# A change to a kernel

A Trainium2 kernel in Tile. Each change is traced through the code before it is run; then its result is given, and at the end why.

## The inputs

From the reference program:

~~~python
D_MODEL = 2048
BATCH = 1
SEQ = 256
DEPTH = 2
CHUNK = 64
Q_BLOCK = 128
N_A = DEPTH // 2
N_B = DEPTH - N_A
RWKV_HEAD = 64
RWKV_HEADS = D_MODEL // RWKV_HEAD
DECAY_LORA = max(32, int(round(1.8 * D_MODEL ** 0.5 / 32)) * 32)
AAA_LORA = max(32, int(round(1.8 * D_MODEL ** 0.5 / 32)) * 32)
GN_EPS = 64e-5
DIFF_HEADS = D_MODEL // 256
DIFF_HEAD_DIM = D_MODEL // DIFF_HEADS // 2
SUBLN_EPS = 1e-5
DEEPNORM_ALPHA = (2.0 * DEPTH) ** 0.25
DEEPNORM_BETA = (8.0 * DEPTH) ** -0.25
LN_EPS = 1e-5
DEPTH_2 = 1
NSA_HEADS = 8
NSA_KV_GROUPS = 2
NSA_HG = NSA_HEADS // NSA_KV_GROUPS
NSA_DK = 128
NSA_WIDTH = NSA_HEADS * NSA_DK
KV_W = NSA_KV_GROUPS * NSA_DK
CMP_BLOCK = 32
CMP_STRIDE = 16
SEL_BLOCK = 64
SEL_TOPN = 16
WINDOW = 512
FORCE = 1e4
NEG = -1e30
RET_HEADS = 4
RET_DK = 256
RET_DV = 256
RET_WIDTH = RET_HEADS * RET_DV
RET_CHUNK = 128
ROPE_BASE = 10000.0
GN_EPS_2 = 1e-6
MIX_WIDTH = NSA_WIDTH + RET_WIDTH
T5_BUCKETS = 32
T5_MAX_DIST = 128
D_FF = 4 * D_MODEL
def setup_inputs(seed=0):
    out = dict(first_inputs(seed))
    for name, value in second_inputs(seed + 1).items():
        if name != "x":
            out[name + "_2"] = value
    return out
def setup_inputs(seed=0):
    import zlib
    import numpy as np
    out = dict(_drawn_inputs(seed))
    spreads = {}
    factors = {'a_mu_lora': 3.639,
     'a_w1': 8.0,
     'a_w2': 8.0,
     'a_k_k': 5.708,
     'a_k_a': 3.93,
     'a_gn_g': 4.117,
     'a_gn_b': 8.0,
     'b_lambda': 8.0,
     'b_subln_g': 5.415,
     'cmp_pe_k_2': 8.0,
     'cmp_b1_k_2': 51.568,
     'cmp_b1_v_2': 8.0}
    for name, (base, spread) in spreads.items():
        noise = np.random.default_rng([zlib.crc32(name.encode()), seed]).standard_normal(out[name].shape)
        drawn = base * np.exp(spread * noise) if base else spread * noise
        out[name] = __import__('jax').numpy.asarray(drawn.astype(out[name].dtype))
    for name, factor in factors.items():
        out[name] = (out[name] * factor).astype(out[name].dtype)
    return out
~~~

## The kernel

This version passes the check below. Parts that the changes do not touch are left out, as marked.

~~~python
import math
from contextlib import ExitStack
import numpy as np
import concourse.bass as bass
import concourse.tile as tile
from concourse import mybir
F32 = mybir.dt.float32
FR = mybir.dt.float32r
AF = mybir.ActivationFunctionType
OP = mybir.AluOpType
AX = mybir.AxisListType.X
PS = bass.MemoryType.PSUM
DRAM = bass.MemoryType.DRAM
D = 2048
T = 256
KT = 16
ALPHA = 4.0 ** 0.25
LN_EPS = 1e-5
GN_EPS = 64e-5
# ... lines 20 to 28 stand in the diff
    c = {}
    p = np.arange(128)
    c["ident"] = np.eye(128, dtype=np.float32)
    same = (p[:, None] // 64) == (p[None, :] // 64)
    incl = same & (p[:, None] <= p[None, :])
# ... lines 34 to 40 stand in the diff
    c["id16"] = np.broadcast_to(np.eye(16, dtype=np.float32).reshape(1, 256), (128, 256))
    k = np.arange(256)
    dist = []
    for tt, hi in ((0, 128), (1, 256)):
        q = tt * 128 + p
        d = np.abs(q[:, None] - k[None, :hi]).astype(np.float64)
        dist.append(np.where(k[None, :hi] // 64 <= q[:, None] // 64, d, 1e32))
    c["dist"] = np.concatenate(dist, 1).astype(np.float32)
    inv = 10000.0 ** (-np.arange(0, 256, 2, dtype=np.float64) / 256)
    inv = inv.astype(np.float32).astype(np.float64)
    ang = (np.arange(256, dtype=np.float64)[:, None] * inv[None, :]).astype(np.float32).astype(np.float64)
    c["cos"] = np.cos(ang).reshape(2, 128, 128).transpose(1, 0, 2).reshape(128, 256).astype(np.float32)
    c["sin"] = np.sin(ang).reshape(2, 128, 128).transpose(1, 0, 2).reshape(128, 256).astype(np.float32)
    dec_r = []
    for h in range(4):
        lg = math.log(1.0 - 2.0 ** (-5.0 - h))
        m, q = p[:, None].astype(np.float64), np.arange(256)[None, :]
        full = np.where(q >= m, np.exp(np.maximum(q - m, 0) * lg), 0.0) / 16.0
        dec_r.append(np.concatenate([full, full[:, :128]], 1))
    c["ret"] = np.concatenate(dec_r, 1).astype(np.float32)
    c["v31"] = (p >= 31).astype(np.float32)[:, None]
    off, parts = {}, []
    n = 0
    for name, a in c.items():
        off[name] = (n, a.shape[1])
        parts.append(a)
        n += a.shape[1]
    pack = np.ascontiguousarray(np.concatenate(parts, 1), dtype=np.float32)
    rel = 255 - np.arange(384)
    nn = np.maximum(rel, 0)
    nf = np.maximum(nn, 1).astype(np.float32)
    large = 16 + (np.log(nf / np.float32(16)) / np.float32(np.log(128 / 16)) * np.float32(16)).astype(np.int32)
    large = np.minimum(large, 31)
    bucket = np.where(nn < 16, nn, large)
    onehot = np.zeros((33, 384), np.float32)
# ... lines 76 to 78 left out
    return pack, off, onehot
_PACK, _OFF, _ONEHOT = const_tables()
def body(tc, I, out, dbg=None, stop=99):
    nc = tc.nc
    V, S, G, PE = nc.vector, nc.scalar, nc.gpsimd, nc.tensor
    dbg = dbg or {}
    with ExitStack() as ctx:
# ... lines 86 to 90 left out
        sm = ctx.enter_context(tc.tile_pool(name="sm", bufs=2))
# ... lines 92 to 94 left out
        def mbank(*dims):
            t = pm.tile([128, 512], F32, tag="m", name="m")
            if dims:
                n = int(np.prod(dims))
                names = "abcd"[:len(dims)]
                return t[:, :n].rearrange(
                    f"p ({' '.join(names)}) -> p {' '.join(names)}", **{k: v for k, v in zip(names, dims)})
            return t
# ... lines 103 to 105 left out
        def const(name, pool=cst, eng=None):
            o, n = _OFF[name]
            t = pool.tile([128, n], F32, tag="c_" + name, name="c_" + name)
            (eng or S).dma_start(t, I["consts"][:, o:o + n])
            return t
        def load(pool, name, src, shape, eng=None, **kw):
            t = pool.tile(shape, F32, tag=name, name=name, **kw)
            (eng or S).dma_start(t, src)
            return t
        def bc_rows(src, n):
            return bass.AP(tensor=src.tensor, offset=src.offset, ap=[[0, 128], [1, n]])
# ... lines 117 to 121 left out
        S.copy(warm, mhalf)
        lnc = cst.tile([128, 15, KT], F32, name="lnc")
        def rpow(dst, src, n):
            G.tensor_tensor(dst, src, mhalf.to_broadcast([128, n]), op=OP.pow)
        def transpose(dst, src, n=128):
            PE.transpose(dst, src, ident[:n, :n])
# ... lines 128 to 134 left out
        def split_from(hlx, g, ks, ts, src):
            h, l = hlx.h[g][:, ks, ts], hlx.l[g][:, ks, ts]
            S.copy(h, src)
            V.tensor_sub(l, src, h.bitcast(F32))
        def tok_to_hl(hlx, g, src, tts=(0, 1)):
            if hlx.h[g] is None:
                hlx.alloc(g)
            for tt in tts:
                p = mbank(4, 128)
                for i in range(4):
                    transpose(p[:, i], src[:, tt, 128 * i:128 * i + 128])
                split_from(hlx, g, slice(0, 4), slice(128 * tt, 128 * tt + 128), p)
# ... lines 147 to 156 left out
        def in_turn(gens):
            live, waiting = [], list(gens)
            while live or waiting:
                if waiting:
                    live.append(waiting.pop(0))
                live = [g for g in live if next(g, "end") is None]
                if live or waiting:
                    yield
# ... lines 165 to 167 left out
        def dense(hlx, w, n=512, ks=None, hook=None):
            acc = [pa.tile([128, 512], F32, tag="acc", name="acc") for _ in range(2)]
            ks = ks or list(range(KT))
            for q in range(0, len(ks), 2):
# ... lines 172 to 174 left out
                for i in range(2):
                    wh = hl.tile([128, 512], FR, tag="wh", name="wh")[:, :n]
                    wl = hl.tile([128, 512], FR, tag="wl", name="wl")[:, :n]
                    S.copy(wh, r[:, i])
                    V.tensor_sub(wl, r[:, i], wh.bitcast(F32))
                    k = ks[q + i]
                    g, kk = divmod(k, 4)
                    first, last = q + i == 0, q + i == len(ks) - 1
                    for tt in range(2):
                        sl = slice(128 * tt, 128 * tt + 128)
                        a, b = hlx.h[g][:, kk, sl], hlx.l[g][:, kk, sl]
                        o = acc[tt][:, :n]
                        PE.matmul(o, a, wh, start=first, stop=False)
                        PE.matmul(o, a, wl, start=False, stop=False)
                        PE.matmul(o, b, wh, start=False, stop=last)
# ... lines 190 to 193 left out
        def norm_between(hlo, w, evac, finish, hlx, src, gain, offset, w_next, wp):
            def tr(g, tt):
                def go(acc):
                    if hlx.h[g] is None:
                        hlx.alloc(g)
                    p = mbank(4, 128)
# ... lines 200 to 202 left out
                    for i in range(4):
                        c = slice(4 * g + i, 4 * g + i + 1)
                        if offset is None:
                            S.activation(y[:, i], p[:, i], AF.Copy, scale=gain[:, c])
                        else:
                            S.activation(y[:, i], p[:, i], AF.Identity, scale=gain[:, c], bias=offset[:, c])
                    split_from(hlx, g, slice(0, 4), slice(128 * tt, 128 * tt + 128), y)
# ... lines 210 to 224 left out
        def residual_ln(res_block, dst):
            stats = sm.tile([128, 2, 4, 6], F32, tag="st", name="st", bufs=1)
# ... lines 227 to 240 left out
        def gain_rows(dst, gain, offset, after=None):
            for j in range(4):
                for tt in range(2):
                    def piece(j=j, tt=tt):
                        d = dst[:, tt, 512 * j:512 * j + 512]
                        E = (G, V)[j % 2]
                        E.tensor_mul(d, d, gain[j])
                        E.tensor_add(d, d, offset[j])
                        if after:
                            after(tt, j)
                    side.append(piece)
# ... lines 252 to 261 left out
        def lag_block(hlx, w, store, hooks, place=0):
            lag = min(LAG, len(store) + 2)
            acc = [pa.tile([128, 512], F32, tag="acc", name="acc") for _ in range(2)]
            parts = {}
            def products(tt, k):
                g, kk = divmod(k, 4)
                sl = slice(128 * tt, 128 * tt + 128)
                a, b = hlx.h[g][:, kk, sl], hlx.l[g][:, kk, sl]
                wh, wl = parts[k]
                PE.matmul(acc[tt], a, wh, start=k == 0, stop=False)
                PE.matmul(acc[tt], a, wl, start=False, stop=False)
                PE.matmul(acc[tt], b, wh, start=False, stop=k == KT - 1)
            for step in range(KT + lag):
# ... lines 275 to 277 left out
                if step < KT:
# ... lines 279 to 288 left out
                    S.copy(wh, raw[:, step % 2])
                    V.tensor_sub(wl, raw[:, step % 2], wh.bitcast(F32))
                    parts[step] = wh, wl
                    products(0, step)
                if step >= lag:
                    products(1, step - lag)
# ... lines 295 to 301 left out
        with ExitStack() as actx:
            ap1 = actx.enter_context(tc.tile_pool(name="ap1", bufs=1))
            ap2 = actx.enter_context(tc.tile_pool(name="ap2", bufs=2))
# ... lines 305 to 307 left out
            for g in range(4):
                if g % 2 == 0:
                    x2g = ap1.tile([128, 2, 4, T], F32, tag=f"AT{g // 2}", name="xg")
                xg.append(x2g[:, g % 2])
# ... lines 312 to 318 left out
            for g in range(4):
                xx = ap2.tile([128, 4, T], F32, tag=("ZR", "KBt")[g // 2], name="xxg", bufs=(3, 2)[g // 2])
                xxg.append(xx)
                E = G if g else V
                for i in range(0, 4, 2):
                    E.tensor_sub(xx[:, i:i + 2, 1:], xg[g][:, i:i + 2, :T - 1], xg[g][:, i:i + 2, 1:])
                    E.tensor_scalar(xx[:, i:i + 2, 0:1], xg[g][:, i:i + 2, 0:1], -1.0, None, op0=OP.mult)
            turns = [0]
            def mix_place():
                turns[0] += 1
                tag = ("ms", "M", "Y", "sig", "Ei")[turns[0] % 5]
                return ap1.tile([128, 2, T], F32, tag=tag, name="ms")
            def mix(dst, x, xx, which, k):
                V.scalar_tensor_tensor(dst, xx, muP[:, which, k:k + 1], x, op0=OP.mult, op1=OP.add)
            def mix_pair(which, q):
                ms = mix_place()
                g, h = divmod(q, 2)
# ... lines 336 to 338 left out
            def mixed(which, ahead=8):
                hx = HL()
                def pair(q):
                    if q % 2 == 0:
                        hx.alloc(q // 2)
                    split_from(hx, q // 2, slice(2 * (q % 2), 2 * (q % 2) + 2), slice(0, T), mix_pair(which, q))
                left = list(range(ahead, 8))
# ... lines 346 to 353 left out
            def mixed_again(which):
                hx = HL()
                for q in range(8):
                    xt = ap2.tile([128, 2, T], F32, tag="k0", name="xt")
                    S.dma_start(xt, I["xT"][:, 2 * q:2 * q + 2])
                    xx = ap1.tile([128, 2, T], F32, tag="xx", name="xx")
# ... lines 360 to 363 left out
                    ms = ap1.tile([128, 2, T], F32, tag="ms", name="ms")
                    for i in range(2):
                        mix(ms[:, i], xt[:, i], xx[:, i], which, 2 * q + i)
                    split_from(hx, q // 2, slice(2 * (q % 2), 2 * (q % 2) + 2), slice(0, T), ms)
# ... lines 368 to 370 left out
            def r_block(j, hook=None):
                acc = dense(hx, I["w_r"][j], hook=hook)
                rT = ap1.tile([128, 4, T], F32, tag="E", name="rT")
                def turn(tt, e):
                    p = mbank(4, 128)
# ... lines 376 to 381 left out
                for tt in range(2):
                    e = ap2.tile([128, 512], F32, tag="k0", name="ev")
                    S.copy(e, acc[tt])
                    soon.append(lambda tt=tt, e=e: turn(tt, e))
            hw = ap1.tile([97, T], F32, name="hw")
            ha = ap1.tile([96, T], F32, name="ha")
            V.memset(hw[96:97], 1.0)
            pt = [mbank(256), mbank(256)]
            def low_rank(q, li):
                w1 = ap1.tile([128, 2, 128], F32, tag="pr", name="lw1")
                S.dma_start(w1, I[("w1", "a1")[li]][:, 2 * q:2 * q + 2])
                wp = ap1.tile([128, 2, 2, 128], FR, tag=("f", "tha")[li], name="lwp")
                S.copy(wp[:, 0], w1)
                V.tensor_sub(wp[:, 1], w1, wp[:, 0].bitcast(F32))
                ms = mix_pair(4 + li, q)
                mh = ap2.tile([128, 2, T], FR, tag="k1", name="mh")
                ml = ap2.tile([128, 2, T], FR, tag="yb", name="ml")
                S.copy(mh, ms)
                V.tensor_sub(ml, ms, mh.bitcast(F32))
                for i in range(2):
                    for n, (a, b) in enumerate(((0, mh), (0, ml), (1, mh))):
                        PE.matmul(pt[li], wp[:, a, i], b[:, i], start=q + i + n == 0, stop=q == 7 and i + n == 3)
            def low_rank_end():
                S.activation(hw[:96], pt[0][:96], AF.Tanh)
                S.copy(ha, pt[1][:96])
# ... lines 407 to 409 left out
            for q in range(8):
                for li in range(2):
                    side.append(lambda q=q, li=li: low_rank(q, li))
                    side.append(lambda: None)
            side.append(low_rank_end)
            for j in range(1, 4):
                r_block(j)
            a0h = ap1.tile([128, KT], F32, name="a0h")
            kah = ap1.tile([128, KT], F32, name="kah")
            kab = ap1.tile([128, KT], F32, name="kab")
# ... lines 420 to 422 left out
            rkm = ap1.tile([128, KT + 24, 2], F32, name="rkm")[:, :KT]
# ... lines 424 to 426 left out
            hx, _ = mixed(1)
            def k_block(j):
                acc = dense(hx, I["w_k"][j])
                kkb = ap1.tile([128, 512], F32, tag="xx", name="kkb")
                S.dma_start(kkb, bc_rows(I["k_k"][512 * j:512 * j + 512], 512))
                kT = ap1.tile([128, 4, T], F32, tag="E", name="kT")
                kkT = ap1.tile([128, 4, T], F32, tag="KB", name="kkT")
                def turn(tt, w, src, dst, cp):
                    p = mbank(4, 128)
# ... lines 436 to 441 left out
                for tt in range(2):
                    k0 = ap2.tile([128, 8, 64], F32, tag="k0", name="k0")
                    k1 = ap2.tile([128, 512], F32, tag="k1", name="k1")
                    k0f = k0.rearrange("p a n -> p (a n)")
                    V.tensor_mul(k0f, acc[tt], kkb)
                    S.copy(k1, acc[tt])
                    sq = ap1.tile([128, 8, 64], F32, tag="sq8", name="sq8")
                    S.activation(sq, k0, AF.Square)
                    ss = sm.tile([128, 8], F32, tag="ss", name="ss")
                    V.reduce_sum(ss, sq, axis=AX)
                    V.tensor_scalar(ss, ss, 1e-24, None, op0=OP.max)
                    rpow(ss, ss, 8)
                    G.tensor_mul(k0, k0, ss[:, :, None].to_broadcast([128, 8, 64]))
                    soon.append(lambda tt=tt, k1=k1: turn(tt, 1, k1, kT, S.copy))
                    later.append(lambda tt=tt, k0f=k0f: turn(tt, 2, k0f, kkT, V.tensor_copy))
                soon.extend(later)
            for j in range(4):
                k_block(j)
            hx, _ = mixed(2)
            vs = []
            def v_block(j, hook):
                acc = dense(hx, I["w_v"][j], hook=hook)
# ... lines 464 to 471 stand in the diff
            S.dma_start(trif, I["consts"][:, _OFF["tri"][0]:_OFF["mask_a"][0]])
            S.copy(tri, trif)
            d2s = [da.tile([2, 16, 4160], F32, name=f"d2_{i}") for i in range(2)]
            zt = ap1.tile([128, 1040], F32, tag="AT0", name="zt")
# ... lines 476 to 481 stand in the diff
                cols = slice(256 * gi, 256 * gi + 256)
                rkl = load(ap2, "rkl", rkd[gi // 2][:, :, u], [128, 3, 2, T], S)
                rj, kg, kkg = rkl[:, 0], rkl[:, 1], rkl[:, 2]
                w2 = load(ap2, "w2", I["w2"][:, :, cols], [97, 2, 256], S)
                zp = mbank(2, 256)
                for tt in range(2):
                    PE.matmul(zp[:, tt], hw[:, 128 * tt:128 * tt + 128], w2[:, 0], start=True, stop=True)
                sl = ap1.tile([128, 2, 256], FR, tag="tha", name="sl")
                sig = ap1.tile([128, 2, 256], F32, name="sig")
                S.activation(sig, zp, AF.Tanh, scale=0.5)
                V.tensor_scalar(sig, sig, 0.5, 0.5, op0=OP.mult, op1=OP.add)
                sh = ap1.tile([128, 2, 256], FR, tag="f", name="sh")
                S.copy(sh, sig)
                V.tensor_sub(sl, sig, sh.bitcast(F32))
                yield 0.9
                E = ap1.tile([128, 2, 2, 2, 128], F32, tag="E", name="E")
                Ei = ap1.tile([128, 2, 2, 128], F32, tag="Ei", name="Ei")
                dec = math.exp(-0.5)
                for ct in range(2):
                    ep = mbank(2, 2, 128)
                    for tt in range(2):
                        for i, part in enumerate((sh, sl)):
                            PE.matmul(ep[:, tt], part[:, tt, 128 * ct:128 * ct + 128], tri, start=i == 0, stop=i == 1)
                    S.activation(E[:, ct], ep, AF.Exp, scale=-dec)
                    S.activation(Ei[:, ct], ep[:, :, 0], AF.Exp, scale=dec)
                PC = sm.tile([128, 2, 4], F32, tag="PC", name="PC", bufs=4)
                V.tensor_copy(PC.rearrange("p c (t e) -> p c t e", t=2), E[:, :, :, 0, 63::64])
                yield 0.9
                zp = mbank(2, 256)
                tha = ap1.tile([128, 2, 256], F32, tag="tha", name="tha")
                f = ap1.tile([128, 2, 256], F32, tag="f", name="f")
                for ct in range(2):
                    PE.matmul(zp[:, ct], w2[:96, 1, 128 * ct:128 * ct + 128], ha, start=True, stop=True)
                for ct in range(2):
                    c = c0 + ct
                    S.activation(tha[:, ct], zp[:, ct], AF.Tanh, bias=a0h[:, c:c + 1], scale=0.5)
                    V.tensor_scalar(f[:, ct], tha[:, ct], kah[:, c:c + 1], kab[:, c:c + 1],
                                    op0=OP.mult, op1=OP.add)
                yield 0.9
                KB = ap1.tile([128, 2, 2, 4, 64], F32, tag="KB", name="KB")
                ZR = ap2.tile([128, 2, 2, 4, 64], F32, tag="ZR", name="ZR", bufs=3)
                q4 = lambda t: t.rearrange("p c t (e n) -> p (c t) e n", e=2)
                KBs = KB.rearrange("p c t s n -> p (c t) s n")
                ZRs = ZR.rearrange("p c t s n -> p (c t) s n")
                c4 = lambda t: t.rearrange("p c (t e n) -> p (c t) e n", t=2, e=2)
                kp = f
                V.tensor_mul(kp, kg, f)
                V.tensor_mul(KBs[:, :, 0::3], c4(kp), q4(Ei))
                ba = tha
                V.scalar_tensor_tensor(ba, tha, 1.0, kkg, op0=OP.add, op1=OP.mult)
# ... lines 532 to 552 stand in the diff
                        PE.matmul(bp[:, tt, 2 * ct:2 * ct + 2], rj[:, ct, 128 * tt:128 * tt + 128],
                                  rkm[:, 2 * gi + ct], start=True, stop=True)
                bon = sm.tile([128, 2, 4], F32, tag="bon", name="bon", bufs=4)
                V.tensor_copy(bon, bp)
                d1 = dr.tile([16, 4160], F32, tag="d1", name="d1")
                ATe = AT.rearrange("p a (t e) n -> p (a t) e n", e=2)
# ... lines 559 to 565 stand in the diff
                blk = [[1040, 64], [64, 16], [1, 16]]
                nc.sync.dma_start(A16, bass.AP(tensor=d1.tensor, offset=d1.offset, ap=blk))
                G.tensor_copy(X16[:, 0].rearrange("p a b -> p (a b)"), id16)
                for s in range(15):
                    n, w = 15 - s, s + 1
                    G.tensor_mul(pr[:, :n, :w], A16[:, s, s + 1:, None].to_broadcast([64, n, w]),
                                 X16[:, 0, s:s + 1, :w].to_broadcast([64, n, w]))
                    G.tensor_add(X16[:, 0, s + 1:, :w], X16[:, 0, s + 1:, :w], pr[:, :n, :w])
                G.tensor_copy(X16[:, 1], X16[:, 0].rearrange("p a b -> p b a"))
                d2 = d2s[gi % 2]
                for v in range(2):
                    G.dma_start(bass.AP(tensor=d2.tensor, offset=d2.offset + v * 66560, ap=blk), X16[:, v])
                W["p", gi] = dict(KB=KB, ZR=ZR, AT=AT, ATe=ATe, PC=PC, bon=bon, d2=d2)
                yield 0.1
            def wkv_products(gi, W, KB, ZR, AT, ATe, PC, bon, d2):
                KBt = ap2.tile([128, 2, 4, 128], F32, tag="KBt", name="KBt")
                for ct in range(2):
                    p = mbank(4, 128)
                    for i in range(4):
# ... lines 585 to 590 stand in the diff
                    nc.sync.dma_start(xd[B].rearrange("p v m t -> p (v m) t"),
                                bass.AP(tensor=d2.tensor, offset=d2.offset + 4160 * eo,
                                        ap=[[64, 64], [8320, 16], [1, 64]]))
                if gi == 0:
# ... lines 595 to 656 stand in the diff
                        for ct in range(2):
                            PE.matmul(sp[:, ct], KBt[:, ct, ci], VU[:, tt, eo, 2 * ct:2 * ct + 2],
                                      start=True, stop=True)
                        Sn = ap2.tile([128, 2, 128], F32, tag="St", name="St")
                        src = sp
                        if ci:
                            V.tensor_add(Sn, sp, St)
                            src = Sn
# ... lines 665 to 689 stand in the diff
                V.tensor_add(y8, y8, st[:, 0, :, None].to_broadcast([128, 8, 64]))
                V.tensor_scalar(st[:, 1], st[:, 1], 1.0 / 64, GN_EPS, op0=OP.mult, op1=OP.add)
                rpow(st[:, 1], st[:, 1], 8)
                E.tensor_mul(y8, y8, st[:, 1, :, None].to_broadcast([128, 8, 64]))
                gn = ap2.tile([128, 2, 256], F32, tag="k1", name="gn")
                G.dma_start(gn, bass.AP(tensor=I["gn"].tensor, offset=I["gn"].offset + 256 * gi,
                                        ap=[[0, 128], [D, 2], [1, 256]]))
                y2 = yb.rearrange("p t a n -> p t (a n)")
                E.tensor_mul(y2, y2, gn[:, 0:1].to_broadcast([128, 2, 256]))
                E.tensor_add(y2, y2, gn[:, 1:2].to_broadcast([128, 2, 256]))
                for tt in range(2):
                    V.tensor_mul(vg[:, tt], vg[:, tt], bon[:, tt, :, None].to_broadcast([128, 4, 64]))
                E.tensor_add(vo[:, :, cols], vo[:, :, cols], y2)
                yield 0.1
            def g_block(j, hook=None, before=None):
                acc = dense(hx, I["w_g"][j], hook=hook)
                before()
                for tt in range(2):
                    th = ap2.tile([128, 512], F32, tag="k0", name="th")
                    S.activation(th, acc[tt], AF.Tanh, scale=0.5)
                    V.scalar_tensor_tensor(th, th, 1.0, acc[tt], op0=OP.add, op1=OP.mult)
                    o = vo[:, tt, 512 * j:512 * j + 512]
                    V.scalar_tensor_tensor(o, o, 0.5, th, op0=OP.mult, op1=OP.mult)
            W = {}
            def begin(gi):
                return wkv_prepare(gi, W)
            def products(gi):
                yield from wkv_products(gi, W, **W.pop(("p", gi)))
            def run(gi):
                while len(vs) <= gi // 2:
                    yield None
                yield from wkv_run(gi, W, **W.pop(gi))
            def finish(gi):
                yield from wkv_finish(gi, **W.pop(("f", gi)))
                W["done"] = gi
# ... lines 725 to 730 stand in the diff
                    m = min(live, key=lambda x: (x[0], x[1]))
                    try:
                        w = next(m[2])
                        m[0] += (w or 0) / m[3]
                        yield w
                    except StopIteration:
                        live.remove(m)
# ... lines 738 to 751 stand in the diff
                yield from finish(7)
            steps = program()
            state = dict(spent=0.0, given=0.0)
            def step():
                try:
                    w = next(steps)
                    state["spent"] = max(state["spent"], state["given"]) if w is None else state["spent"] + w
                    return True
                except StopIteration:
                    return False
            def hook():
                state["given"] += PLAN / (8 * KT)
                while state["spent"] < state["given"] and step():
                    pass
            for j in range(4):
                v_block(j, hook)
            hx = mixed_again(3)
            def done_to(gi):
                while W.get("done", -1) < gi:
# ... lines 771 to 782 left out
        with tc.tile_pool(name="lna", bufs=2) as wp:
            def res_a(tt, j):
                xr = load(wp, "xr", I["x"][128 * tt:128 * tt + 128, 512 * j:512 * j + 512], [128, 512], G, bufs=4)
# ... lines 786 to 791 left out
        def silu_gate(o, acc, wp, scale=None, half=0.5):
            th = wp.tile([128, 512], F32, tag="th", name="th")
            S.activation(th, acc, AF.Tanh, scale=half)
            if scale is not None:
                z = wp.tile([128, 512], F32, tag="gz", name="gz")
                S.activation(z, acc, AF.Copy, scale=scale)
# ... lines 798 to 800 left out
        def block_T(dst, acc, wp, scale=None):
            def turn(tt, e):
                p = mbank(4, 128)
# ... lines 804 to 806 left out
            for tt in range(2):
                e = wp.tile([128, 512], F32, tag="ev", name="ev")
                if scale is None:
                    S.copy(e, acc[tt])
                else:
                    S.activation(e, acc[tt], AF.Copy, scale=scale[:, tt:tt + 1])
                soon.append(lambda tt=tt, e=e: turn(tt, e))
        x2 = x1
        hx2 = HL()
        yp_ = ctx.enter_context(tc.tile_pool(name="yp", bufs=1))
        with ExitStack() as bctx:
# ... lines 818 to 820 left out
            lamp = load(b1, "lamp", bc_rows(I["lam"], 512), [128, 512], G)
# ... lines 822 to 824 left out
            V.reduce_sum(lm[:, 0:2], lv[:, :, 0], axis=AX)
# ... lines 826 to 829 left out
            sub = load(b1, "sub", bc_rows(I["subln"], 256), [128, 256], G)
# ... lines 831 to 839 left out
            for j in range(4):
                acc = dense(hx1, I["w_vb"][j])
                for tt in range(2):
                    S.copy(vt[:, tt, 512 * j:512 * j + 512], acc[tt])
# ... lines 844 to 846 left out
            def diff_head(h, qT):
# ... lines 848 to 851 left out
                for tt in range(2):
                    nk = 128 * (tt + 1)
                    p = mbank(2, nk)
                    for m in range(2):
                        PE.matmul(p[:, m], qT[:, 2 * (h % 2) + m, 128 * tt:128 * tt + 128], kT[:, 2 * h + m, :nk],
                                  start=True, stop=True)
                    sb = b2.tile([128, 2, 256], F32, tag="sb", name="sb", bufs=4)[:, :, :nk]
                    V.scalar_tensor_tensor(sb, p, scale,
                                           bias[:, None, 128 * tt:128 * tt + nk].to_broadcast([128, 2, nk]),
                                           op0=OP.mult, op1=OP.add)
                    mx = sm.tile([128, 4], F32, tag="mx", name="mx")
                    sums = sm.tile([128, 2], F32, tag="sums", name="sums")
                    V.reduce_max(mx[:, 0:2], sb, axis=AX)
                    V.tensor_scalar(mx[:, 0:2], mx[:, 0:2], -1.0, None, op0=OP.mult)
                    for m in range(2):
                        S.activation(sb[:, m], sb[:, m], AF.Exp, bias=mx[:, m:m + 1], accum_out=sums[:, m:m + 1])
# ... lines 868 to 871 left out
                    sbs.append(sb)
                yield
                yield
                for tt in range(2):
                    pT = mbank(2, 128)
# ... lines 877 to 880 left out
                    aTs.append(aT)
                yield
                for tt in range(2):
                    o = mbank(256)
                    for k in range(tt + 1):
                        PE.matmul(o, aTs[tt][:, k], vt[:, k, 256 * h:256 * h + 256], start=k == 0, stop=k == tt)
                    oe = b2.tile([128, 256], F32, tag="oe", name="oe")
                    junk = b2.tile([128, 256], F32, tag="junk", name="junk")
                    S.copy(oe, o)
                    S.activation(junk, o, AF.Square, accum_out=ss[:, tt:tt + 1])
                    ops.append(oe)
# ... lines 892 to 896 left out
            for j in range(4):
# ... lines 898 to 900 left out
                for h in (2 * j, 2 * j + 1):
                    heads.append(diff_head(h, qT))
                side.append(stepped(in_turn(heads)))
            hob = HL()
            for j in range(4):
# ... lines 906 to 910 left out
                soon.append(lambda j=j: tok_to_hl(hob, j, ob[:, :, 512 * j:512 * j + 512]))
# ... lines 912 to 914 left out
        def rms_stats(parts, n=2):
            r = sm.tile([128, n], F32, tag=f"rms{n}", name="rms")
            V.reduce_sum(r, parts, axis=AX)
# ... lines 918 to 920 left out
        def square_part(src, tt, j, parts, wp):
            junk = wp.tile([128, 512], F32, tag="ev", name="jk")
            S.activation(junk, src[:, tt, 512 * j:512 * j + 512], AF.Square, accum_out=parts[:, tt, j:j + 1])
        ssC = cst.tile([128, 3, 2, 4], F32, name="ssC")
        with tc.tile_pool(name="lnb", bufs=2) as wp:
# ... lines 926 to 934 left out
        with ExitStack() as cctx:
# ... lines 936 to 945 left out
            oneh = load(c1, "oneh", I["onehot"], [33, 384], G)
# ... lines 947 to 950 left out
            def t5_table():
                p = mbank(384)
                PE.matmul(p[:8], t5t, oneh, start=True, stop=True)
                V.tensor_copy(t5s, p[:8])
                G.dma_start(t5d, t5s)
                G.dma_start(t5r, bass.AP(tensor=t5d.tensor, offset=t5d.offset, ap=[[0, 128], [384, 8], [1, 384]]))
                G.dma_start(T5, bass.AP(tensor=t5r.tensor, offset=t5r.offset + 127,
                                        ap=[[8 * 384 - 1, 128], [384, 8], [1, 256]]))
            G.dma_start(v31, I["consts"][:, _OFF["v31"][0]:_OFF["v31"][0] + 1])
# ... lines 960 to 963 left out
            cw2 = load(c1, "cw2", I["cmp_w2"], [128, 2, 128], G)
# ... lines 965 to 983 left out
            def compress(kv):
                hp = mbank(2, 15)
                def fetch(i):
                    nc.sync.dma_start(cw1[:, i % 2], I["cmp_w1"][kv, :, 4 * i:4 * i + 4])
                def piece(i):
                    if i == 0:
                        for ver in range(2):
                            V.tensor_add(cAB[:, ver].rearrange("p g (n l) -> p g n l", l=16),
                                         cT[:, 2 * kv:2 * kv + 2].rearrange("p g (n l) -> p g n l", l=16),
                                         peT[:, kv, None, None, 16 * ver:16 * ver + 16].to_broadcast([128, 2, 16, 16]))
# ... lines 994 to 997 left out
                    for l in range(4 * i, 4 * i + 4):
                        ver, lo = divmod(l, 16)
                        src = cAB[:, ver].rearrange("p g (n l) -> p g n l", l=16)
                        PE.matmul(hp, cw1[:, i % 2, l % 4], src[:, :, ver:ver + 15, lo], start=l == 0, stop=l == 31)
# ... lines 1002 to 1012 left out
                def finish():
                    if kv == 0:
                        p = mbank(2, 15)
                        PE.matmul(p, cw2[:, 0], z[:, 2], start=True, stop=True)
                        V.tensor_copy(kcT[:, :, :15], p)
                    else:
                        p = mbank(2, 128)
                        for g in range(2):
                            PE.matmul(p[:15, g], z[:, 2, g], cw2[:, 1], start=True, stop=True)
# ... lines 1022 to 1025 left out
            def gate_products():
                whl = c1.tile([128, 2 * KT, 2, 32], FR, tag="rt0", name="whl")[:, :KT]
                S.copy(whl[:, :, 0], wg)
                V.tensor_sub(whl[:, :, 1], wg, whl[:, :, 0].bitcast(F32))
                p = mbank(256)
                for k in range(KT):
                    g, kk = divmod(k, 4)
                    PE.matmul(p[:64], whl[:, k], hx2.h[g][:, kk], start=k == 0, stop=k == KT - 1,
                              skip_group_check=True)
                    PE.matmul(p[:32], whl[:, k, 0], hx2.l[g][:, kk], start=False, stop=k == KT - 1,
                              skip_group_check=True)
                S.copy(gT, p[:64])
            def gate_finish():
                for tt in range(2):
                    p = mbank(64)
# ... lines 1041 to 1049 left out
            for i in range(2):
                acc = dense(hx2, I["w_in0"][3 + i])
                for tt in range(2):
                    e = c2.tile([128, 512], F32, tag="ev", name="ev")
                    S.activation(e[:, :256], acc[tt][:, :256], AF.Copy, scale=rs2[:, tt:tt + 1])
                    S.activation(vcat[:, i, tt], acc[tt][:, 256:], AF.Copy, scale=rs2[:, tt:tt + 1])
                    def turn_k(i=i, tt=tt, e=e):
                        p = mbank(2, 128)
# ... lines 1058 to 1060 left out
                    soon.append(turn_k)
# ... lines 1062 to 1143 left out
            def ret_head(h):
# ... lines 1145 to 1158 left out
                st = sm.tile([128, 2, 6], F32, tag="rst", name="rst")
# ... lines 1160 to 1195 left out
        with tc.tile_pool(name="d1", bufs=1) as d1, tc.tile_pool(name="d2", bufs=2) as d2:
# ... lines 1197 to 1216 left out
        with ExitStack() as mctx:
# ... lines 1218 to 1221 left out
            def up(qd):
# ... lines 1223 to 1323 left out
~~~

## The check

Each version is built for the chip and then run in the instruction-level simulator with its race detector on. The run must end, and the outputs must be finite and agree with the reference within bounds. A version can fail by a data race, a semaphore race, a deadlock, NaN or inf, wrong values, a read of memory that it has not written, or a refusal by the build. The simulator fills memory that was never written with NaN and refuses most reads of bytes that still belong to an earlier tile. Tile gives a tile its slot at its first write; tiles of one tag take their slots in the order in which the code first writes them, while other ready work may be reordered; a deadlock over slots is found when the kernel is built. The race detector takes semaphore waits and drains, with what follows from them, as order. Queue order serves between TensorE's matmuls and transposes, except in the row-tile case below; on another engine it does not order a compute instruction's write after an earlier compute instruction's read, whatever the distance. It also counts as data races, when nothing orders them, two engines on one PSUM bank and 32-partition quadrant, reads included; two matmuls from different row tiles of one tiling mode into one bank and quadrant; and two Pool instructions in which different Q7 cores both read or both write the same 16 partitions, the cores being counted from each operand's start partition. A wait on an engine's compute instruction covers its earlier compute instructions. Most reads of SBUF or PSUM bytes last written under another tensor's name are refused, padding included.

## Change 1, to the kernel above

~~~diff
--- before.py
+++ after.py
@@ -20,9 +20,9 @@
 RMS_EPS = 1e-6
 LAM_INIT = 0.8 - 0.6 * math.exp(-0.3)
 MASKED = -1e30
-PLAN = 203.0
-SP = ((0.0, 0.2), (0.2, 0.8), (0.6, 0.8))
-PAUSE = 8.0
+PLAN = 230.0
+SP = ((0.35, 0.55), (0.2, 0.8), (0.6, 0.8))
+SLOW = 4.0
 AHEAD = 2
 LAG = 10
 def const_tables():
@@ -34,7 +34,7 @@
     excl = same & (p[:, None] < p[None, :])
     c["tri"] = np.concatenate([incl, excl], 1).astype(np.float32)
     s, t = p[:, None] % 64, np.arange(64)[None, :]
-    c["mask_a"] = np.concatenate([s < t, s <= t], 1).astype(np.float32)
+    c["mask_a"] = np.concatenate([s <= t, s < t, s <= t], 1).astype(np.float32)
     r = p[:, None] % 64
     c["off"] = (r // 16 > t // 16).astype(np.float32)
     c["bdiag"] = same.astype(np.float32)
@@ -464,8 +464,10 @@
                 for tt in range(2):
                     S.copy(vo[:, tt, 512 * j:512 * j + 512], acc[tt])
                 vs.append(j)
-            tables = load(ap1, "tables", I["consts"][:, _OFF["mask_a"][0]:_OFF["id16"][0]], [128, 320])
-            mask_a, off, bdiag = tables[:, 0:128], tables[:, 128:192], tables[:, 192:320]
+            tables = load(ap1, "tables", I["consts"][:, _OFF["mask_a"][0]:_OFF["id16"][0]], [128, 384])
+            off, bdiag = tables[:, 192:256], tables[:, 256:384]
+            mask_a = bass.AP(tensor=tables.tensor, offset=tables.offset,
+                             ap=[list(tables.ap[0]), [0, 2], [64, 2], [1, 128]])
             id16 = load(ap1, "id16", I["consts"][0:64, _OFF["id16"][0]:_OFF["id16"][0] + 256], [64, 256])
             tri = ap1.tile([128, 256], FR, name="tri")
             trif = ap1.tile([128, 256], F32, tag="pr", name="trif")
@@ -476,6 +478,7 @@
             G.memset(zt, 0.0)
             for d2 in d2s:
                 G.dma_start(bass.AP(tensor=d2.tensor, offset=d2.offset, ap=[[1040, 128], [1, 1040]]), zt)
+            zc, rc = (slice(64, 128), slice(0, 64)), (slice(0, 64), slice(64, 128))
             def wkv_prepare(gi, W):
                 c0 = 2 * gi
                 u = slice(2 * (gi % 2), 2 * (gi % 2) + 2)
@@ -532,21 +535,25 @@
                 V.scalar_tensor_tensor(KBs[:, :, 1:3].rearrange("p a s n -> p a (s n)"),
                                        ba.rearrange("p c (t n) -> p (c t) n", t=2), -0.5,
                                        Ei.rearrange("p c t n -> p (c t) n"), op0=OP.mult, op1=OP.mult)
-                V.tensor_mul(ZRs[:, :, 0::2], c4(kkg), q4(E[:, :, :, 1]))
-                V.tensor_mul(ZRs[:, :, 1::2], c4(rj), q4(E[:, :, :, 0]))
+                V.tensor_mul(ZRs[:, :, 1:3].rearrange("p a s n -> p a (s n)"),
+                             kkg.rearrange("p c (t n) -> p (c t) n", t=2),
+                             E[:, :, :, 1].rearrange("p c t n -> p (c t) n"))
+                V.tensor_mul(ZRs[:, :, 0::3], c4(rj), q4(E[:, :, :, 0]))
                 V.tensor_mul(rj, rj, kp)
                 yield 0.1
                 AT = ap1.tile([128, 4, 4, 128], F32, tag=f"AT{gi % 3}", name="AT")
-                for ch in range(4):
-                    ct, h = divmod(ch, 2)
-                    hb = slice(64 * h, 64 * h + 64)
-                    p = mbank(4, 128)
+                for ct in range(2):
+                    ps = [mbank(4, 128) for _ in range(2)]
                     for ci in range(4):
                         tt, eo = divmod(ci, 2)
-                        PE.matmul(p[:, ci], KB[hb, ct, tt, 2 * eo:2 * eo + 2], ZR[hb, ct, tt, 2 * eo:2 * eo + 2],
-                                  start=True, stop=True)
-                    V.tensor_mul(AT[:, ch], p, mask_a[:, None, :].to_broadcast([128, 4, 128]))
-                    yield 0.9
+                        for h in range(2):
+                            hb = slice(64 * h, 64 * h + 64)
+                            PE.matmul(ps[h][:, ci], KB[hb, ct, tt, 2 * eo:2 * eo + 2],
+                                      ZR[hb, ct, tt, 2 * eo:2 * eo + 2], start=True, stop=True)
+                    for h in range(2):
+                        V.tensor_mul(AT[:, 2 * ct + h].rearrange("p (t e) n -> p t e n", e=2),
+                                     ps[h].rearrange("p (t e) n -> p t e n", e=2), mask_a)
+                    yield 1.2
                 bp = mbank(2, 4)
                 for tt in range(2):
                     for ct in range(2):
@@ -559,7 +566,7 @@
                 for eo in range(2):
                     B = slice(64 * (1 - eo), 64 * (1 - eo) + 64)
                     nc.sync.dma_start(bass.AP(tensor=d1.tensor, offset=d1.offset + 4160 * eo,
-                                              ap=[[64, 64], [8320, 8], [1, 64]]), ATe[B, :, eo, 0:64])
+                                              ap=[[64, 64], [8320, 8], [1, 64]]), ATe[B, :, eo, zc[eo]])
                 A16 = ap1.tile([64, 16, 16], F32, tag="A16", name="A16")
                 X16 = ap1.tile([64, 2, 16, 16], F32, tag="X16", name="X16")
                 pr = ap1.tile([64, 16, 16], F32, tag="pr", name="pr")
@@ -585,6 +592,15 @@
                         transpose(p[:, i], KB[:, ct, i // 2, 2 * (i % 2):2 * (i % 2) + 2])
                     S.copy(KBt[:, ct], p)
                 yield 0.9
+                Zt = ap1.tile([128, 2, 2, 128], F32, tag="Zt", name="Zt")
+                for ct in range(2):
+                    p = mbank(4, 128)
+                    for i in range(4):
+                        transpose(p[:, i], ZR[:, ct, i // 2, 2 * (i % 2):2 * (i % 2) + 2])
+                    for eo in range(2):
+                        B = slice(64 * (1 - eo), 64 * (1 - eo) + 64)
+                        (S.copy, V.tensor_copy)[eo](Zt[B, ct], p[B, eo::2])
+                yield 0.9
                 xd = ap1.tile([128, 2, 8, 64], F32, tag="xd", name="xd")
                 for eo in range(2):
                     B = slice(64 * (1 - eo), 64 * (1 - eo) + 64)
@@ -595,62 +611,71 @@
                     dump("AT", AT)
                     dump("KBt", KBt)
                     dump("ZR", ZR)
-                W[gi] = dict(AT=AT, ATe=ATe, ZR=ZR, KBt=KBt, PC=PC, bon=bon, xd=xd)
+                W[gi] = dict(AT=AT, ATe=ATe, ZR=ZR, KBt=KBt, PC=PC, bon=bon, xd=xd, Zt=Zt)
                 yield 0.1
-            def wkv_run(gi, W, AT, ATe, ZR, KBt, PC, bon, xd):
+            def wkv_run(gi, W, AT, ATe, ZR, KBt, PC, bon, xd, Zt):
                 cols = slice(256 * gi, 256 * gi + 256)
                 X, XT = xd[:, 0], xd[:, 1]
+                Bs = [slice(64, 128), slice(0, 64)]
+                Ks = [slice(0, 64), slice(64, 128)]
                 def mm8(lhs, rhs):
                     p = mbank(8, 64)
                     for m in range(8):
                         for eo in range(2):
-                            B = slice(64 * (1 - eo), 64 * (1 - eo) + 64)
+                            B = Bs[eo]
                             PE.matmul(p[B, m], lhs(m, eo, B), rhs(m, eo, B), start=True, stop=True)
                     return p
                 of = lambda t: (lambda m, eo, B: t[B, m])
                 M = ap1.tile([128, 8, 64], F32, tag="M", name="M")
                 Y = ap1.tile([128, 8, 64], F32, tag="Y", name="Y")
-                XT2 = ap2.tile([128, 8, 64], F32, tag="XT2", name="XT2")
-                p = mm8(lambda m, eo, B: ATe[B, m, eo, 0:64], of(X))
+                XT2 = ap1.tile([128, 8, 64], F32, tag="XT2", name="XT2")
+                p = mm8(lambda m, eo, B: ATe[B, m, eo, zc[eo]], of(X))
                 V.tensor_mul(M, p, off[:, None, :].to_broadcast([128, 8, 64]))
-                yield 1.3
+                yield 1.1
                 prev = XT
                 for dst in (XT2, Y, XT2):
                     p = mm8(of(M), of(prev))
                     V.tensor_add(dst, p, XT)
                     prev = dst
-                    yield 1.3
+                    yield 1.1
                 if gi == 0:
                     dump("XT2", XT2)
                 VU = ap1.tile([128, 2, 2, 4, 64], F32, tag="VU", name="VU")
                 vg = vo[:, :, cols].rearrange("p t (a n) -> p t a n", a=4)
                 S.copy(VU[0:64, :, 0], vg[0:64])
                 S.copy(VU[64:128, :, 1], vg[64:128])
+                AV = ap1.tile([128, 8, 64], F32, tag="Y", name="AV")
+                p = mm8(lambda m, eo, B: AT[Ks[eo], m // 2, 2 * (m % 2) + eo, zc[eo]],
+                        lambda m, eo, B: vg[Ks[eo], m % 2, m // 2])
+                S.copy(AV, p)
+                yield 1.1
+                ps = [mbank(2, 2, 64) for _ in range(2)]
+                for ct in range(2):
+                    for tt in range(2):
+                        for eo, h in ((0, 0), (1, 1), (0, 1), (1, 0)):
+                            hb = slice(64 * h, 64 * h + 64)
+                            PE.matmul(ps[eo][hb, ct, tt], Zt[Bs[eo], ct, tt, hb], XT2[Bs[eo], 4 * ct + 2 * h + tt],
+                                      start=True, stop=True)
+                for eo in range(2):
+                    V.tensor_copy(ZR[:, :, :, 1 + eo], ps[eo])
+                yield 0.9
+                p = mm8(of(XT2), of(AV))
+                for eo in range(2):
+                    S.copy(VU[Bs[eo], :, eo], p[Bs[eo]].rearrange("p (a t) n -> p t a n", t=2))
+                yield 1.1
                 yb = ap2.tile([128, 2, 4, 64], F32, tag="yb", name="yb")
                 st = sm.tile([128, 4, 8], F32, tag="gst", name="gst")
                 St = None
                 for ci in range(4):
                     tt, eo = divmod(ci, 2)
-                    B = slice(64 * (1 - eo), 64 * (1 - eo) + 64)
-                    K = slice(64 * eo, 64 * eo + 64)
-                    qp = mbank(4, 64)
-                    for ch in range(4):
-                        PE.matmul(qp[B, ch], AT[K, ch, ci, 0:64], vg[K, tt, ch], start=ch == 0,
-                                  stop=ch == 3 and ci == 0, skip_group_check=True)
+                    B, K = Bs[eo], Ks[eo]
+                    zp = mbank(4, 64)
                     if ci:
                         for ct in range(2):
-                            PE.matmul(qp[B, 2 * ct:2 * ct + 2], ZR[:, ct, tt, 2 * eo], St[:, ct],
-                                      start=False, stop=ct == 1, skip_group_check=True)
-                    Q = ap2.tile([128, 4, 64], F32, tag="Q", name="Q")
-                    S.copy(Q[B], qp[B])
-                    yield 0.7
-                    up = mbank(4, 64)
-                    for ch in range(4):
-                        PE.matmul(up[B, ch], XT2[B, 2 * ch + tt], Q[B, ch], start=True, stop=True)
-                    S.copy(VU[B, tt, eo], up[B])
-                    yield 0.4
-                    if eo == 0:
-                        yp = mbank(4, 64)
+                            PE.matmul(zp[:, 2 * ct:2 * ct + 2], ZR[:, ct, tt, 2 * eo:2 * eo + 2], St[:, ct],
+                                      start=ct == 0, stop=False, skip_group_check=True)
+                        V.tensor_add(VU[B, tt, eo], zp[B], VU[B, tt, eo])
+                        yield 0.6
                     Sn = None
                     if ci < 3:
                         sp = mbank(2, 128)
@@ -665,25 +690,19 @@
                         for ct in range(2):
                             V.scalar_tensor_tensor(Sn[:, ct], src[:, ct], PC[:, ct, ci:ci + 1], bdiag,
                                                    op0=OP.mult, op1=OP.mult)
-                        yield 0.4
-                    for ct in range(2):
-                        if ci:
-                            PE.matmul(yp[K, 2 * ct:2 * ct + 2], ZR[:, ct, tt, 2 * eo + 1], St[:, ct],
-                                      start=ct == 0, stop=False, skip_group_check=True)
-                        for ch in (2 * ct, 2 * ct + 1):
-                            PE.matmul(yp[K, ch], AT[:, ch, ci, 64:128], VU[:, tt, eo, ch],
-                                      start=ci == 0 and ch == 0, stop=ch == 3, skip_group_check=True)
+                    for ch in range(4):
+                        PE.matmul(zp[K, ch], AT[:, ch, ci, rc[eo]], VU[:, tt, eo, ch],
+                                  start=ci == 0 and ch == 0, stop=ch == 3, skip_group_check=True)
+                    S.copy(yb[K, tt], zp[K])
                     St = Sn
-                    if eo == 1:
-                        for ch in range(4):
-                            S.activation(yb[:, tt, ch], yp[:, ch], AF.Copy, accum_out=st[:, 0, 4 * tt + ch:4 * tt + ch + 1])
-                    yield 0.7
+                    yield 1.1
                 W["f", gi] = dict(yb=yb, st=st, bon=bon, vg=vg)
             def wkv_finish(gi, yb, st, bon, vg):
                 cols = slice(256 * gi, 256 * gi + 256)
                 E = V if gi == 7 else G
                 y8 = yb.rearrange("p t a n -> p (t a) n")
                 sq = ap1.tile([128, 8, 64], F32, tag="sq8", name="sq8")
+                V.reduce_sum(st[:, 0], y8, axis=AX)
                 V.tensor_scalar(st[:, 0], st[:, 0], -1.0 / 64, None, op0=OP.mult)
                 for i in range(8):
                     S.activation(sq[:, i], y8[:, i], AF.Square, bias=st[:, 0, i:i + 1], accum_out=st[:, 1, i:i + 1])
@@ -725,6 +744,9 @@
             def chain(*gs):
                 for g in gs:
                     yield from g
+            def slow(g, by):
+                for w in g:
+                    yield w and w * by
             def merge(*gs):
                 live = [[a, i, g, t / (b - a)] for i, (g, t, a, b) in enumerate(gs)]
                 while live:
@@ -738,14 +760,14 @@
             def program():
                 while soon or side:
                     yield None
-                yield from chain(begin(0), products(0), begin(1))
-                yield PAUSE
+                yield from slow(begin(0), SLOW)
+                yield from slow(merge((products(0), 1.9, 0.0, 1.0), (begin(1), 6.3, 0.0, 0.9)), SLOW)
                 for gi in range(8):
-                    gs = [(run(gi), 13.6, 0.0, 1.0)]
+                    gs = [(run(gi), 13.7, 0.0, 1.0)]
                     if gi + 1 < 8:
-                        gs.append((products(gi + 1), 1.0, *SP[0]))
+                        gs.append((products(gi + 1), 1.9, *SP[0]))
                     if gi + 2 < 8:
-                        gs.append((begin(gi + 2), 6.5, *SP[1]))
+                        gs.append((begin(gi + 2), 6.3, *SP[1]))
                     if gi:
                         gs.append((finish(gi - 1), 0.1, *SP[2]))
                     yield from merge(*gs)
~~~

### Trace

1. Hunks in order.
- `PLAN`, `SP`, `SLOW`: pacing constants.
- `mask_a` constant grows to 192 columns: `[s<=t, s<t, s<=t]`.
- `tables` becomes [128, 384]; `mask_a` is a hand-built 4-D pattern.
- `zc`, `rc`: column halves per `eo`.
- `ZR` slots reordered to [r0, z0, z1, r1]; the `AT` loop holds two "m" banks and interleaves row tiles `h`.
- `d1` store reads `ATe[B, :, eo, zc[eo]]`.
- New tile `Zt` [128,2,2,128] in `ap1`, filled by `S.copy` and `V.tensor_copy` from one bank.
- `wkv_run`: `XT2` moves to `ap1`; new `AV` (tag "Y"); two `ps` banks; `ZR` slots 1, 2 overwritten; `VU` prefilled; `zp` replaces `qp`, `up`, `yp`; `Q` removed.
- `wkv_finish`: `reduce_sum` into `st[:, 0]`.
- `slow`, `program`: new issue order.

2. Mask. Widths 192 + 64 + 128 = 384 match the load; `off` sits at 192:256, `bdiag` at 256:384. The pattern `[0,2],[64,2],[1,128]` gives e=0 columns 0:128 = [s<=t | s<t] and e=1 columns 64:192 = [s<t | s<=t]. For eo=0 the moving operand is slots 0:2 = [r0, z0], so r gets `<=`, z gets `<`; `zc[0]` = 64:128, `rc[0]` = 0:64. For eo=1 slots 2:4 = [z1, r1], `zc[1]` = 0:64, `rc[1]` = 64:128. Masks and halves agree; the highest column read is 191.

3. `ZR` writes. `ZRs[:, :, 1:3]` merged is 128 contiguous elements per (c t), matching `kkg` and `E[:, :, :, 1]` at [128, 4, 128]. `ZRs[:, :, 0::3]` covers slots 0 and 3. All four slots are written.

4. `AT` loop. Do row tiles meet in a bank? h=0 (rows 0:64) writes `ps[0]`, h=1 (rows 64:128) writes `ps[1]`; two live tiles have separate banks. Each bank is filled over all 512 columns before `V.tensor_mul` reads it, with one PSUM input only.

5. `Zt`. Transpose i = 2·tt + eo puts slots 2eo, 2eo+1 on partitions 0:64, 64:128. eo=0: z0 is the second slot, partitions 64:128 = B; eo=1: z1 is first, 0:64 = B. `p[B, eo::2]` is [64, 2, 128] and matches `Zt[B, ct]`. ScalarE reads quadrants 2, 3 and VectorE quadrants 0, 1 of one bank; the Trainium skill, "PSUM — Partial Sum Buffer", states that different quadrants of one bank run clean. Both halves are written for both `ct`.

6. The `AV` product through `mm8`. The lines are `PE.matmul(p[B, m], lhs(m, eo, B), rhs(m, eo, B), ...)` with operands `AT[Ks[eo], ...]` and `vg[Ks[eo], ...]`.
- m=0, eo=0: operands on partitions 0:64, output 64:128, columns 0:64.
- m=0, eo=1: operands on 64:128, output 0:64, same columns.
- m=7 repeats this at columns 448:512.
Two row tiles write one bank. Do they share a quadrant? Row tile 0 only ever writes quadrants 2, 3; row tile 64 only quadrants 0, 1. The check counts the pair only on the same bank and quadrant, so this call is clean on its own. Index m = 2·ch + tt agrees with `m // 2`, `m % 2` and with `ATe`'s `(a t)`.

7. The `ps[eo]` products. `lhsT` = `Zt[Bs[eo], ct, tt, hb]`, `rhs` = `XT2[Bs[eo], 4ct+2h+tt]`; index 2·(2ct+h)+tt is right. Bank `ps[0]` takes only row tile 64, `ps[1]` only row tile 0; within a bank h selects column tiles. All 256 columns on 128 partitions are written. `out[c, t]` = sum over s of Z[s, c]·XT2[s, t], which folds the old `up` product into Z. `V.tensor_copy(ZR[:, :, :, 1 + eo], ps[eo])` lands on z0 and z1; their earlier readers (AT matmuls, Zt transposes) read the same tile and Tile draws the write-after-read edges.

8. Slot reuse across row tiles. Successive `mm8` banks change which row tile writes quadrants 2, 3 (row 64 in the `of` calls, row 0 in AV). A reused slot is granted after the release, which follows the evacuating `V.tensor_add` or `S.copy`, itself waiting on the matmuls. That chain is semaphore order.

9. Tag "Y". `Y` is last read by the third `mm8(of(M), of(prev))`; `AV` is first written by `S.copy(AV, p)` afterwards, so one slot suffices. `AV` is read by `mm8(of(XT2), of(AV))` before the next group's `Y`. `XT2` and `Zt`: `products(gi+1)` now starts at 0.35 with rate 1.9/0.2 = 9.5. `run(gi)` reads `Zt` after 1.1·5 = 5.5 of 13.7, clock 0.40, and issues that step when its clock reads 0.40. Its clocks run 0, .08, .16, .24, .32, then .40. Products step one (`KBt`) issues at .35, moving to .445; run issues the `ps` step at .40, moving to .467; the `Zt` step issues at .445, after the last read of the old `Zt`. `xd` follows at .54, long after the last `XT` read. Even with one slot each, writes follow reads in issue order. The `bufs` of `pm` is left out; the old code held `yp`, `qp`, `up`, `sp` and the passing `pt` holds two; the new code holds `zp` across one yield.

10. Does `begin` wait on `zp`? At a yield 0.6, `zp` is open. With three or more slots the oldest are released by instructions already issued. The old code held `yp` across five yields beside new banks one at a time. The slot count is unseen and is not guessed at.

11. Chunk loop, written-bits.
- ci=0: `zp[0:64, ch]`, start only at ch=0; bits cleared on quadrants 0, 1, later columns overwrite. `VU[:, 0, 0]` has K from `vg`, B from the prefill. Only `zp[K]` is read.
- ci=1: ct=0 starts over 128 partitions, clearing all four quadrants; ct=1 overwrites columns 128:256. Slots [z1', r1] put z on 0:64 = B and r on 64:128 = K. `V.tensor_add` reads `zp[B]`; the AT matmuls add into `zp[K]`, and they read the updated `VU`, so they wait for the add. `S.copy(yb[K, tt], zp[K])` follows them.
- ci=2: slots [r0, z0'] give r on 0:64 = K, z on 64:128 = B. ci=3 mirrors ci=1 without `Sn`.
All these matmuls contract over 128 rows, one row tile. `V` reads `zp[B]` while the group lacks a stop; a synchronised mid-group read is allowed by the hardware per the same PSUM page, and the matmuls carry `skip_group_check=True`.

12. `st[:, 0]` loses its `accum_out` writer and gains `V.reduce_sum` over a fully written `yb` (K halves for both `tt`). Algebra: U = XT2ᵀ(A·v) + (Z·XT2)ᵀ·St equals the old XT2ᵀ(A·v + Z·St).

13. Space per partition: `Zt` +2048 B, `tables` +256 B, `XT2` −2048 B, `Q` −2048 B; a net fall.

14. Order: `begin(1)` merges with `products(0)`; `KB` (one slot) is read in the first step of `products(0)`, issued first, before `begin(1)` writes it. `products(1)` at .35 follows the finished `begin(1)`; `begin(gi+2)` writes `KB` at its fourth step, .2 + 2.7/10.5 = .457, after .35.

15. No fault was found on the printed lines. The riskiest new access is the read of `zp[B]` amid its group, closed by the AT matmuls depending on `V.tensor_add(VU[B, tt, eo], ...)`; next is the AV `mm8`, closed by disjoint quadrants. Bank pressure remains possible but unseen. The forecast is a pass.

Verdict before the run: it passes the check (chance of passing: 66 in 100).

### Result

The version passed the check. It also gave the right result on a Trainium2 chip.

## Why change 1 passed

A near version failed with a data race:

~~~text
PsumBankConflict: PSUM bank conflict (core 0): PE WRITE(m_3188) and the earlier PE WRITE(m_3188) both use PSUM bank 7, partitions 64-95, and nothing orders them: the earlier instruction is PE instruction #1388 and engine PE is only synchronized with PE instructions through #1370. PSUM collision: two Tensor Engine matmuls from different row tiles (stationary operands at SBUF partitions 0 and 64, tiling mode 64x64) write the same PSUM bank quadrant (partitions 64-127 and 64-127) without ordering. The PE array runs different row tiles of one tiling mode concurrently; on trn2 this is NRT error 1004 (PSUM_COLLISION) at 4 or more fp32 columns per matmul and silently wrong sums at 1-2 columns.
[cut]
~~~

From that version to this one:

~~~diff
--- before.py
+++ after.py
@@ -650,13 +650,13 @@
                 S.copy(AV, p)
                 yield 1.1
-                p = mbank(2, 2, 2, 64)
+                ps = [mbank(2, 2, 64) for _ in range(2)]
                 for ct in range(2):
                     for tt in range(2):
                         for eo, h in ((0, 0), (1, 1), (0, 1), (1, 0)):
                             hb = slice(64 * h, 64 * h + 64)
-                            PE.matmul(p[hb, ct, tt, eo], Zt[Bs[eo], ct, tt, hb], XT2[Bs[eo], 4 * ct + 2 * h + tt],
+                            PE.matmul(ps[eo][hb, ct, tt], Zt[Bs[eo], ct, tt, hb], XT2[Bs[eo], 4 * ct + 2 * h + tt],
                                       start=True, stop=True)
-                for ct in range(2):
-                    V.tensor_copy(ZR[:, ct, :, 1:3], p[:, ct])
+                for eo in range(2):
+                    V.tensor_copy(ZR[:, :, :, 1 + eo], ps[eo])
                 yield 0.9
                 p = mm8(of(XT2), of(AV))
~~~

The weakest place is the new product of `Zt` and `XT2` in `wkv_run`. Its stationary operand `Zt[Bs[eo], ct, tt, hb]` starts at partition 64 for eo=0 and at 0 for eo=1, while the output partitions follow `hb`. Over `((0, 0), (1, 1), (0, 1), (1, 0))` both row tiles write both halves: 64:128 is written by (1, 1) from row 0, then by (0, 1) from row 64.

The rule comes from the check and the message: matmuls from different row tiles of one tiling mode must not write the same bank and quadrant unordered, and queue order does not order them. The Trainium skill, "PSUM — Partial Sum Buffer", reports the same collision on trn2.

`ps = [mbank(2, 2, 64) for _ in range(2)]` with output `ps[eo][hb, ct, tt]` gives each row tile its own bank. The near version wrote `p[hb, ct, tt, eo]` into one bank, `mbank(2, 2, 2, 64)`. Its message names stationary operands at partitions 0 and 64, both writing partitions 64-127 of bank 7, likely (1, 1) then (0, 1). Disjoint columns per `eo` gave no protection.

`mm8` also mixes row tiles in one bank, but each row tile keeps to its own `p[B, m]` half. The simulator and the chip run both accepted that. The near version on a chip: not run.

The trace in hindsight. Two side remarks are false, and neither touches the verdict. Step 10 counts five yields for the old `yp` from the `mbank` call, but the slot comes at the first write, so the bank was held across four at most. Step 12 drops a transpose: with Z[s, c] as in step 7, the folded term is (Zᵀ·XT2)ᵀ·St. Step 7 decided it: `ps[0]` takes only row tile 64 and `ps[1]` only row tile 0, which is the line the near version lacked. Step 6 closed the `AV` call by disjoint quadrants. Step 15 ranked the mid-group read of `zp[B]` and `AV` above the `ps` banks, though the near failure lies at `ps`.

Steps 9 and 10 rested on the left-out `bufs` of `pm`, while step 13 counted from the printed `bufs=2` of `ap2`. The successful build settles slot pressure and space. The run settles the mid-group read and slot reuse across row tiles.

To carry over. When a change adds 64-row matmuls whose operand half and output half are picked by different indices, list row tile, bank and output quadrant for every loop trip. Two row tiles of one tiling mode landing unordered on one bank and quadrant collide even in disjoint columns.
